# A change to a kernel

A Trainium2 kernel in raw Bass. Each change is traced through the code before it is run; then its result is given, and at the end why.

## The inputs

From the reference program:

~~~python
D_MODEL = 1024
BATCH = 1
SEQ = 256
DEPTH = 2
N_RET_HEADS = 4
RET_HEAD_DIM = 128
RET_WIDTH = N_RET_HEADS * RET_HEAD_DIM
POOL_WINDOWS = (2, 4, 8, 16)
POOL_GROUP_DIM = 128
POOL_WIDTH = len(POOL_WINDOWS) * POOL_GROUP_DIM
MIX_WIDTH = RET_WIDTH + POOL_WIDTH
IN_WIDTH = 4 * RET_WIDTH + POOL_WIDTH
CHUNK = 128
ROPE_BASE = 10000.0
CONV_WIDTH = 31
D_FF = -(-8 * D_MODEL // (3 * 256)) * 256
EPS = 1e-6
N_EVEN = (DEPTH + 1) // 2
N_ODD = DEPTH // 2
N_MIXERS = 2
CONV_WIDTH_2 = 3
HEAD_DIM = 64
N_Q_HEADS = D_MODEL // HEAD_DIM
N_KV_HEADS = 4
GROUP = N_Q_HEADS // N_KV_HEADS
WINDOW = 128
BLOCK = 128
D_FF_2 = ((8 * D_MODEL // 3 + 255) // 256) * 256
QKV_WIDTH = (N_Q_HEADS + 2 * N_KV_HEADS) * HEAD_DIM
N_CONV_LAYERS = (DEPTH + 1) // 2
N_ATTN_LAYERS = DEPTH // 2
_drawn_inputs = setup_inputs
def setup_inputs(seed=0):
    out = dict(first_inputs(seed))
    for name, value in second_inputs(seed + 1).items():
        if name != "x":
            out[name + "_2"] = value
    return out
def setup_inputs(seed=0):
    import zlib
    import numpy as np
    out = dict(_drawn_inputs(seed))
    spreads = {}
    factors = {'conv_b_pw1': 7.315,
     'conv_b_dw': 3.604,
     'conv_ln_b': 7.818,
     'conv_b_pw2': 4.713,
     'attn_q_gain_2': 5.508,
     'attn_k_gain_2': 7.588,
     'attn_sinks_2': 74.83}
    for name, (base, spread) in spreads.items():
        noise = np.random.default_rng([zlib.crc32(name.encode()), seed]).standard_normal(out[name].shape)
        drawn = base * np.exp(spread * noise) if base else spread * noise
        out[name] = __import__('jax').numpy.asarray(drawn.astype(out[name].dtype))
    for name, factor in factors.items():
        out[name] = (out[name] * factor).astype(out[name].dtype)
    return out
~~~

## The kernel

This version passes the check below. Parts that the changes do not touch are left out, as marked.

~~~python
from contextlib import ExitStack
import numpy as np
import concourse.bass as bass
from concourse import mybir
F32 = mybir.dt.float32
F32R = mybir.dt.float32r
I32 = mybir.dt.int32
ALU = mybir.AluOpType
ACT = mybir.ActivationFunctionType
AX = mybir.AxisListType
P = 128
D = 1024
T = 256
KD = D // P
# ... lines 15 to 38 left out
C_ID, C_DEC, C_NEG, C_COR = 0, 128, 128 + 1024, 1536
NCONST = 1600
V_TAPS, V_MASK, V_TURN = 0, 512, 528
NCONV = 656
# ... lines 43 to 118 left out
    before = {key: order[n - 4] if n >= 4 else (("s", 2, 0), ("x", 0, 0), ("x", 1, 0), ("w", 1, 0))[n]
              for n, key in enumerate(order)}
# ... lines 121 to 131 left out
        self.sem, self.n = sem, 0
# ... lines 133 to 136 left out
def model_kernel(nc, w, poolw, xT, pos, cols, rows, consts, convs, shifts, out):
    ctx = ExitStack()
    with ctx:
        def sb(name, shape, dt=F32):
            return ctx.enter_context(nc.sbuf_tensor(name, shape, dt))
        def sem(name):
            return ctx.enter_context(nc.semaphore(name))
# ... lines 144 to 153 left out
        cv = sb("cv", [P, NCONV])
# ... lines 155 to 162 left out
        st = sb("st", [P, 6, 2])
# ... lines 164 to 166 left out
        banks = ctx.enter_context(nc.psum_tensor("banks", [P, 8, 512], F32))
        ident = cst[:, C_ID:C_ID + P]
        s_first, s_raw = [sem(f"first{i}") for i in range(EARLY + 1)], [sem(f"raw{i}") for i in range(RAW)]
        s_x, s_cst, s_col0, s_col = [sem(f"x{i}") for i in range(4)], sem("cst"), sem("col0"), sem("col")
        s_row, s_pw, s_pos, s_out, s_cv = sem("row"), sem("pw"), sem("pos"), sem("out"), sem("cv")
# ... lines 172 to 194 left out
        def sync_program(e):
# ... lines 196 to 211 left out
            e.dma_start(cv[:, :], convs).then_inc(s_cv, 16)
            for c in range(6, w.shape[0]):
# ... lines 214 to 216 left out
                if u == KD - 3:
# ... lines 218 to 222 left out
                    e.wait_ge(s_conv, KD)
# ... lines 224 to 238 left out
        def early_hi(e, k):
            e.wait_ge(s_first[max(k // 2 + 1, min(k, 1)) if k else 0], 16)
            e.activation(early_half(hi_t, k), early_raw(k), ACT.Copy).then_inc(s_hi if k % 2 else s_hi_half, 1)
# ... lines 242 to 245 left out
        def split_hi(e, p):
# ... lines 247 to 249 left out
            e.activation(hi_t[:, p % RING, :], raw_of(p), ACT.Copy).then_inc(s_hi, 1)
# ... lines 251 to 265 left out
        def act_xh(e, i, k):
            if i:
                e.wait_ge(s_h, h_done(i, k))
            e.activation(xh[:, k, :], h[:, k, :], ACT.Copy, scale=gain(i, k)).then_inc(s_xh, 1)
# ... lines 270 to 300 left out
        def tile(e, g, dst, k, parts, first, last, arrives=None):
# ... lines 302 to 313 left out
            m = e.matmul(dst, lo_t[:, slot, c], parts[:, k, 0, :], start=False, stop=last, skip_group_check=True)
# ... lines 315 to 349 left out
        def strip(e, g, dsts, k, first, last, arrives=None):
            slot, r = piece(e, g)
            c = slice(r * P, (r + 4) * P)
            for i in range(2):
# ... lines 354 to 364 left out
                m = e.matmul(dsts[i], xh[:, k, t], lo_t[:, slot, c], start=False, stop=last, skip_group_check=True)
# ... lines 366 to 375 left out
        def pe_col_sums(e, i):
# ... lines 377 to 380 left out
            for n, sums in enumerate((ssum, ssum2)[:2 if i == 4 else 1]):
                for a in range(2):
                    c = 2 * n + a
                    m = e.transpose(ps[:, c * P:(c + 1) * P], sums[:, a * P:(a + 1) * P], ident)
            m.then_inc(s_col_sums, 1)
        def dve_mean(e, i):
            e.wait_ge(s_col_sums, i + 1)
            ps = banks[:, rms_bank(i), :]
            n = dv.mark(e.tensor_reduce(st[:, 0, :], by_half(ps[:, 0:T]), AX.X, ALU.add))
            if i == 4:
                n = dv.mark(e.tensor_reduce(st[:, 2, :], by_half(ps[:, T:2 * T]), AX.X, ALU.add))
            e.wait_ge(dv.sem, n)
            m = e.tensor_scalar(st[:, 0, :], st[:, 0, :], 1.0 / D, EPS, ALU.mult, ALU.add)
            if i == 4:
                m = e.tensor_scalar(st[:, 2, :], st[:, 2, :], 1.0 / D, None, ALU.mult)
            m.then_inc(s_mean, 1)
        def pool_pow(e, i):
            e.wait_ge(s_mean, i + 1)
            e.tensor_tensor(st[:, 1, :], st[:, 0, :], mh[:, 0:2], ALU.pow).then_inc(s_pow, 1)
        def spread_tokens(e, dst, row):
            for a in range(2):
                m = e.transpose(dst[:, a * P:(a + 1) * P], st[:, row, a:a + 1].broadcast_to([P, P]), ident)
# ... lines 403 to 425 left out
        def pe_ffn(e, f):
# ... lines 427 to 440 left out
            for n in range(KD):
                if n >= 3:
                    e.wait_ge(s_h, h_done(i + 1, n - 3))
                for first, last in ((0, 16), (16, KF)) if n == 0 else ((0, KF),):
                    broad_run(e, g0 + UP_TILES + KF * n + first, [DOWN_BANKS[n % 3]] * (last - first), range(first, last), f2,
# ... lines 446 to 513 left out
        def act_ffn(e, f):
            i, g0, s = 2 * f + 1, G_FFN[f], 2 * f + 1
            def high(u):
                e.wait_ge(s_gated, KF * f + u + 1)
                e.activation(fh[:, u, :], m_ring[u % 2], ACT.Copy).then_inc(s_fh, 1)
            def side(u):
# ... lines 520 to 522 left out
                e.activation(halves(b_ring[u % 2]), pair_of(u, 1), ACT.Copy).then_inc(s_side, 1)
# ... lines 524 to 559 left out
        def pe_out_blocks(e, s, g0, n_outer, order, first, last):
            for b in range(first, last):
# ... lines 562 to 602 left out
        def act_start(e):
            e.dma_start(col[:, 0:FIRST_COLS], cols[:, 0:FIRST_COLS]).then_inc(s_col0, 16)
            e.wait_ge(s_one, 1)
            e.activation(st[:, 5, 0:1], one[:, 0:1], ACT.Copy)
# ... lines 607 to 704 left out
        def pe_retention(e):
# ... lines 706 to 744 left out
            for pr in range(2):
                e.wait_ge(s_fl, f_done(0, 2 * pr + 1))
                for hd in (2 * pr, 2 * pr + 1):
                    for a in range(2):
                        e.wait_ge(s_on, a + 1)
                        m = e.transpose(banks[:, pr, (2 * (hd % 2) + a) * P:(2 * (hd % 2) + a + 1) * P],
                                        on[:, a, hd * P:(hd + 1) * P], ident)
# ... lines 752 to 770 left out
        def act_retention(e):
            hi_to(e, 51)
            e.activation(st[:, 5, 0:1], one[:, 0:1], ACT.Sin)
# ... lines 774 to 776 left out
            for u, c in zip(range(4), (51, 59, 67, 75)):
# ... lines 778 to 782 left out
                e.activation(tb[u % 2][0:64], ps[64:128], ACT.Copy)
                e.activation(tb[u % 2][64:128], ps[0:64], ACT.Copy).then_inc(s_swap, 1)
# ... lines 785 to 787 left out
            for half in range(2):
                hi_to(e, G_G + 12 + 12 * half)
                e.wait_ge(s_pp, half + 1)
                for a in range(2):
                    gi = 2 * half + a
                    e.activation(fh[:, 4 + gi, :], banks[:, half, a * T:(a + 1) * T], ACT.Copy,
# ... lines 794 to 802 left out
            for hd in range(4):
                e.wait_ge(s_o, hd + 1)
                e.activation(fh[:, hd, :], oT[:, hd, :], ACT.Copy).then_inc(s_fh, 1)
        def dve_retention(e):
# ... lines 807 to 823 left out
            def values(a):
                m = vm[:, 4 * a:4 * a + 4]
                n = dv.mark(e.tensor_reduce(m, by_head(banks[:, 4 + a, :]), AX.X, ALU.add))
                e.wait_ge(dv.sem, n)
                n = dv.mark(e.tensor_scalar(m, m, st[:, 1, a:a + 1], 1.0 / P, ALU.mult, ALU.mult))
                e.wait_ge(dv.sem, n)
                e.scalar_tensor_tensor(by_head(vt[:, a, :]), by_head(banks[:, 4 + a, :]), st[:, 1, a:a + 1],
# ... lines 831 to 867 left out
            window(2)
            lo_to(e, G_G + 12)
            masked(1)
            pooled_low(0)
            gates(0)
            window(3)
            lo_to(e, G_G + 20)
            masked(2)
            masked(3)
            gates(1)
            lo_to(e, G_G + 28)
            pooled_low(1)
            for a in range(2):
                e.wait_ge(s_osq, a + 1)
                n = dv.mark(e.tensor_reduce(gst[:, 4 * a:4 * a + 4], by_head(osq[a]), AX.X, ALU.add))
            e.wait_ge(dv.sem, n)
            e.tensor_scalar(gst[:, 0:8], gst[:, 0:8], 1.0 / P, EPS, ALU.mult, ALU.add).then_inc(s_gmean, 1)
            lo_to(e, G_MO + 4)
            e.wait_ge(s_gpow, 1)
            for a in range(2):
                e.tensor_tensor(by_head(on[:, a, :]), by_head(banks[:, 6 + a, :]), stretch(gst[:, 8 + 4 * a:12 + 4 * a], 2, P),
                                ALU.mult).then_inc(s_on, 1)
            lo_to(e, G_MO + 20)
            def low(hd):
                e.wait_ge(s_fh, f_done(0, 4 + hd))
                e.tensor_tensor(fl[:, hd, :], oT[:, hd, :], fh[:, hd, :].bitcast(F32), ALU.subtract).then_inc(s_fl, 1)
            for hd in range(4):
                e.wait_ge(s_turned, hd // 2 + 1)
                e.wait_ge(s_gs, hd // 2 + 1)
                e.scalar_tensor_tensor(oT[:, hd, :], banks[:, hd // 2, (hd % 2) * T:(hd % 2 + 1) * T], colv("ret_g", hd),
                                       gs[:, hd, :], ALU.mult, ALU.mult).then_inc(s_o, 1)
                if hd:
                    low(hd - 1)
            low(3)
            lo_to(e, G_MO + 32)
        def pool_retention(e):
            pl.mark(e.memset(up[:, :, 0:16], 0.0))
            pool_pow(e, 0)
            read = {0: 0, 1: 0}
            at = 0
            e.wait_ge(s_cst, 16)
            for gi in range(4):
                e.wait_ge(s_u, gi // 2 + 1)
                cur = up[:, gi, :]
                for s in range(gi + 1):
                    sh = 1 << s
                    low = 2 * sh - 1
                    dst = wide[at % 2]
                    if read[at % 2]:
                        e.wait_ge(s_y, read[at % 2])
                    e.wait_ge(pl.sem, pl.n)
                    pl.mark(e.tensor_tensor(dst[:, low:UPW], cur[:, low:UPW], cur[:, low - sh:UPW - sh], ALU.add))
                    read[at % 2] = 0
                    cur = dst
                    at += 1
                e.wait_ge(pl.sem, pl.n)
                e.tensor_tensor(cur[:, 16:32], cur[:, 16:32], cst[:, C_COR + 16 * gi:C_COR + 16 * gi + 16],
                                ALU.mult).then_inc(s_win, 1)
                read[(at - 1) % 2] = gi + 1
            e.wait_ge(s_gmean, 1)
            e.tensor_tensor(gst[:, 8:16], gst[:, 0:8], mh[:, 0:8], ALU.pow).then_inc(s_gpow, 1)
        US_C, SW, NU = 288, 144, 3
        ROW = 8 * SW
        u_r = [scratch(n * US_C, US_C) for n in range(NU)]
        C0 = NU * US_C
        ct_r = [scratch(C0 + n * 512, 512) for n in range(2)]
        cs_r = [scratch(C0 + 1024 + n * T, T) for n in range(2)]
        C1 = C0 + 1024 + 2 * T
        dw = scratch(C1, 8 * T).rearrange("p (a b) -> p a b", a=8)
        C2 = C1 + 8 * T
        NQ = 4
        dsq = scratch(C2, NQ * T).rearrange("p (a b) -> p a b", a=NQ)
        sum_q = scratch(C2 + NQ * T, T)
        C3 = C2 + (NQ + 1) * T
        NE, NS = 6, 6
        idle = f2[:, KD:KF, :, :].rearrange("p a b c -> p (a b c)").bitcast(F32)
        stack = [idle[:, n * 8 * SW:(n + 1) * 8 * SW].rearrange("p (g t) -> p g t", g=8) for n in range(NS)]
        diags = [scratch(C3 + n * PIECE, PIECE) for n in range(NE)]
        assert C3 + NE * PIECE <= SCR and NS * 8 * SW <= (KF - KD) * 2 * T
        crows = [sq[:, n, :] for n in range(2)]
# ... lines 948 to 959 stand in the diff
        def c_pair(u, half):
            return banks[:, CPAIRS[u % 3]:CPAIRS[u % 3] + 2, half * T:(half + 1) * T]
        def store_unit(e, u):
            e.wait_ge(s_cu, u + 1)
            kept = bass.AP(shifts, u * P * US_C, [[SW, P], [P * SW, 2], [1, SW]])
            to = s_late[u - KD + 3] if u >= KD - 3 else s_kept
            e.dma_start(kept, u_r[u % NU].rearrange("p (o t) -> p o t", o=2)).then_inc(to, 16)
        def load_stack(e, u):
            if u >= NS:
                e.wait_ge(s_conv, u - NS + 1)
            for o in range(2):
                again = bass.AP(shifts, u * P * US_C + o * P * SW, [[ROW, 16], [1, 4], [1, ROW - 4]])
                flat = stack[u % NS][64 * o:64 * o + 64, :, :].rearrange("p g t -> p (g t)")
                e.dma_start(flat[:, 0:ROW - 4], again).then_inc(s_stack[u % NS], 16)
        def send_unit(e, u):
            if u:
                e.wait_ge(s_kept, 16 * u)
            store_unit(e, u)
            if u:
                load_stack(e, u - 1)
        def pe_conformer(e):
            for u in range(KD):
                if u >= len(CPAIRS):
                    e.wait_ge(s_cup, u - len(CPAIRS) + 1)
                if u == 1:
                    pe_col_sums(e, 2)
                if u == 2:
                    pe_spread(e, 2)
                broad_run(e, G_PW1 + 16 * u, [CPAIRS[u % 3]] * KD + [CPAIRS[u % 3] + 1] * KD, [*range(KD), *range(KD)], x2, KD - 1,
                          (lambda k: x_of(2, k)) if u == 0 else None, LAST_LATE if u == 0 else range(2 * KD))
                if u == 4:
                    pe_conv(e, 0)
                    pe_conv(e, 1)
                if u == 5:
                    pe_turn(e, 0)
                    pe_turn(e, 1)
                if u == 6:
                    e.wait_ge(s_dw, 2)
                    plain(e, banks[:, CONV_BANKS[1], 0:T], one[:, :], dw[:, 0, :], True, False)
                    plain(e, banks[:, CONV_BANKS[1], 0:T], one[:, :], dw[:, 1, :], False, True).then_inc(s_cpart, 1)
            pe_conv(e, 2)
# ... lines 1001 to 1024 stand in the diff
            pe_out_blocks(e, 2, G_PW2, N_CONF, range(KD), 0, 8 * N_CONF)
            pe_out_rest(e, 2, G_PW2, N_CONF, range(KD))
        def pe_keep_warm(e, n):
            for _ in range(n):
                plain(e, banks[:, 1, 0:P], one[:, :], one[:, :])
        def pe_stat(e, dst, src, start, stop):
            for a in range(2):
                m = plain(e, dst[:, a:a + 1], src[:, a * P:(a + 1) * P], part[:, 0:1], start and a == 0, stop)
            return m
        def pe_conv(e, u):
            e.wait_ge(s_diag, u + 1)
            e.wait_ge(s_stack[u % NS], 32 * (u // NS + 1))
            if u == 2:
                e.wait_ge(s_dw, 1)
            if u == 3:
                e.wait_ge(s_shift, 1)
            if u in (4, 5):
# ... lines 1042 to 1059 stand in the diff
            def squares(first, n):
                if first == 0:
                    e.wait_ge(s_cen, 1)
                else:
                    e.wait_ge(s_dw, first + 1)
                if first >= NQ:
                    e.wait_ge(s_sumq, max(1, first - NQ))
                e.activation(dsq[:, first % NQ:first % NQ + n, :], dw[:, first:first + n, :], ACT.Square).then_inc(s_csq, 1)
            def conv_out(u):
                e.wait_ge(s_conv, u + 1)
                if u >= 2:
                    e.wait_ge(s_turned_c, u - 1)
                e.activation(crows[u % 2], banks[:, CONV_BANKS[u], 0:T], ACT.Copy).then_inc(s_crow, 1)
            for u in range(KD):
                c = G_PW1 + 16 * (u + 1)
                hi_to(e, c)
                e.wait_ge(s_tiles, upto(c - 1))
                if u:
                    e.wait_ge(s_cup, u)
                e.activation(halves(cb), c_pair(u, 1), ACT.Copy).then_inc(s_cside, 1)
                if u < KD - 1:
                    hi_to(e, c + 3)
                for v in ((), (0, 1))[u == 1] if u < 2 else (u,):
                    e.wait_ge(s_cscaled, v + 1)
                    if v >= 2:
                        e.wait_ge(s_cu, v - 1)
                    e.activation(cs_r[v % 2], ct_r[v % 2][:, T:2 * T], ACT.Sigmoid,
                                 bias=colv("b_pw1", 8 + v)).then_inc(s_sig, 1)
                if KD - 3 <= u < KD - 1:
                    store_unit(e, u)
                if u == 4:
                    conv_out(0)
                    conv_out(1)
                if u == 6:
                    hi_to(e, c + 11)
            conv_out(2)
            store_unit(e, KD - 1)
            conv_out(3)
            squares(0, 2)
            hi_to(e, G_PW2)
            conv_out(4)
            squares(2, 1)
            conv_out(5)
            squares(3, 1)
# ... lines 1104 to 1111 stand in the diff
            for j in range(KD):
                if j == 4:
                    hi_to(e, G_PW2 + 20)
                e.wait_ge(s_cn, j + 1)
                if j >= NQ:
                    e.wait_ge(s_fl, f_done(2, j - NQ))
                e.activation(dsq[:, j % NQ, :], dw[:, j, :], ACT.Silu, scale=colv("ln_g", j),
                             bias=colv("ln_b", j)).then_inc(s_cz, 1)
                e.wait_ge(s_cz, j + 1)
                e.activation(fh[:, j, :], dsq[:, j % NQ, :], ACT.Copy).then_inc(s_fh, 1)
        def dve_diagonals(e, u):
            if u >= NE:
                e.wait_ge(s_conv, u - NE + 1)
            by_tap = cv[:, V_TAPS + 64 * u:V_TAPS + 64 * u + 64]
            e.tensor_tensor(diags[u % NE].rearrange("p (a c) -> p a c", c=16), stretch(cv[:, V_MASK:V_MASK + 16], 1, 64),
                            stretch(by_tap, 2, 16), ALU.mult).then_inc(s_diag, 1)
        def dve_conformer(e):
            def add(u):
                e.wait_ge(s_cside, u + 1)
                if u >= 2:
                    e.wait_ge(s_cu, u - 1)
                e.tensor_tensor(halves(ct_r[u % 2]), c_pair(u, 0), halves(cb), ALU.add).then_inc(s_cup, 1)
            def scale(u):
                both = halves(ct_r[u % 2])
                e.wait_ge(s_cup, u + 1)
                if u < KD - 1:
                    e.tensor_tensor(both, both, stretch(rbc[:, :], 1, 2), ALU.mult).then_inc(s_cscaled, 1)
                    return
                e.tensor_tensor(both[:, 1, :], both[:, 1, :], rbc[:, :], ALU.mult).then_inc(s_cscaled, 1)
                n = dv.mark(e.tensor_tensor(both[:, 0, :], both[:, 0, :], rbc[:, :], ALU.mult))
                e.wait_ge(dv.sem, n)
            def glu(u):
                e.wait_ge(s_cpad, 1)
                e.wait_ge(s_sig, u + 1)
                e.wait_ge(s_cscaled, u + 1)
                if u >= NU:
                    e.wait_ge(s_kept, 16 * (u - NU + 1))
                assert u - NU < KD - 3
                def by_token(t):
                    return t.rearrange("p (j o) -> p o j", o=2)
                to = u_r[u % NU].rearrange("p (o j) -> p o j", o=2)[:, :, 15:15 + T // 2]
                e.scalar_tensor_tensor(to, by_token(ct_r[u % 2][:, 0:T]), colv("b_pw1", u), by_token(cs_r[u % 2]),
                                       ALU.add, ALU.mult).then_inc(s_cu, 1)
            def take(u):
                ps = banks[:, CONV_BANKS[u], 0:T].rearrange("p (o j) -> p j o", o=2)
                to = dw[:, u, :].rearrange("p (j o) -> p j o", o=2)
                e.wait_ge(s_turned_c, u + 1)
                if u < 2:
                    e.tensor_scalar(to, ps, colv("b_dw", u), None, ALU.add).then_inc(s_dw, 1)
                else:
                    by = shift.rearrange("p (j o) -> p j o", o=2)
                    e.scalar_tensor_tensor(to, ps, colv("b_dw", u), by, ALU.add, ALU.subtract).then_inc(s_dw, 1)
            def gather_d(u):
                e.wait_ge(s_dw, u + 1)
                e.wait_ge(s_sumd, u - 1)
                e.tensor_tensor(sum_d, sum_d, dw[:, u, :], ALU.add).then_inc(s_sumd, 1)
            def gather_q(u):
                e.wait_ge(s_csq, u)
                e.wait_ge(s_sumq, u - 1)
                e.tensor_tensor(sum_q, sum_q, dsq[:, u % NQ, :], ALU.add).then_inc(s_sumq, 1)
            lo_to(e, G_PW1 + 16)
            dve_mean(e, 2)
            add(0)
            lo_to(e, G_PW1 + 32)
            add(1)
            dve_rbc(e, 2)
            scale(0)
            scale(1)
            glu(0)
            glu(1)
            for u in range(2, KD):
                c = G_PW1 + 16 * (u + 1)
                lo_to(e, c)
                add(u)
                scale(u)
                if u < KD - 1:
                    lo_to(e, c + 3)
                glu(u)
                if u == 4:
                    dve_diagonals(e, 6)
                    dve_diagonals(e, 7)
                if u == 5:
                    take(0)
                    take(1)
                if u == 6:
                    e.wait_ge(s_cpart, 1)
                    e.tensor_scalar(shift, banks[:, CONV_BANKS[1], 0:T], 1.0 / (2 * P), None, ALU.mult).then_inc(s_shift, 1)
                    e.wait_ge(s_shift, 1)
                    e.tensor_tensor(dw[:, 0:2, :], dw[:, 0:2, :], stretch(shift, 1, 2), ALU.subtract).then_inc(s_cen, 1)
# ... lines 1201 to 1207 stand in the diff
                    e.wait_ge(s_csq, 1)
# ... lines 1209 to 1221 stand in the diff
            e.wait_ge(dv.sem, n)
            e.scalar_tensor_tensor(st[:, 0, :], banks[:, STAT_BANKS[1], 0:2], EPS, st[:, 4, :], ALU.add,
                                   ALU.subtract).then_inc(s_cmean, 1)
            for j in range(KD):
                if j == 4:
                    lo_to(e, G_PW2 + 20)
                e.wait_ge(s_csp, 1)
                n = dv.mark(e.tensor_tensor(dw[:, j, :], dw[:, j, :], banks[:, NORM_BANKS[0], 0:T], ALU.subtract))
                e.wait_ge(s_csp, 2)
                e.wait_ge(dv.sem, n)
                e.tensor_tensor(dw[:, j, :], banks[:, NORM_BANKS[1], 0:T], dw[:, j, :], ALU.mult).then_inc(s_cn, 1)
                if j:
                    low(e, j - 1)
            low(e, KD - 1)
        def low(e, j):
            e.wait_ge(s_fh, f_done(2, j))
            e.tensor_tensor(fl[:, j, :], dsq[:, j % NQ, :], fh[:, j, :].bitcast(F32), ALU.subtract).then_inc(s_fl, 1)
        def pool_conformer(e):
            e.wait_ge(s_fl, f_done(1, KF - 1))
            e.memset(scr[:, 0:NU * US_C], 0.0).then_inc(s_cpad, 1)
            pool_pow(e, 2)
            e.wait_ge(s_cmean, 1)
            e.tensor_tensor(st[:, 1, :], st[:, 0, :], mh[:, 0:2], ALU.pow).then_inc(s_cpow, 1)
        US = 8 + T
        su_r = [scratch(n * US, US) for n in range(2)]
        S0 = 2 * US
        sb_r = [scratch(S0 + n * T, T) for n in range(2)]
        sc_r = [scratch(S0 + 2 * T + n * T, T) for n in range(2)]
        sy_r = [scratch(S0 + 4 * T + n * T, T) for n in range(2)]
        r1b = scratch(SCR - T, T)
        s_spad, s_sc1, s_su, s_stap, s_sy, s_sgate, s_res = (
            sem("spad"), sem("sc1"), sem("su"), sem("stap"), sem("sy"), sem("sgate"), sem("res"))
        def pe_short(e):
            for u in range(16):
                j = u // 2
                n_banks = len(SHORT_BANKS)
                if u >= n_banks:
                    e.wait_ge(s_sc1 if u % 2 else s_su, (u - n_banks) // 2 + 1)
                for t in range(2 - u % 2):
                    for k in range(KD):
                        half, of = divmod(LAST_LATE[8 * t + k], KD) if u == 0 else (t, k)
                        c = 24 * j + 16 * (u % 2) + 8 * half + of
                        if c == 24:
                            pe_col_sums(e, 4)
                        if c == 48:
                            pe_spread(e, 4)
                        tile(e, G_CI + c, banks[:, SHORT_BANKS[u % n_banks], half * T:(half + 1) * T], of, x2,
                             of == 0 and (u > 0 or half == 0), of == KD - 1, x_of(4, of) if u == 0 else None)
            e.wait_ge(s_su, KD)
            e.wait_ge(s_sc1, KD - 1)
            pe_out_blocks(e, 4, G_CO, N_SHORT, range(KD), 0, 8 * N_SHORT)
            pe_out_rest(e, 4, G_CO, N_SHORT, range(KD))
        def short_c(u):
            return G_CI + max(24 * (u // 2) + (16, 24)[u % 2], 48)
        def act_short(e):
            for u in range(16):
                j = u // 2
                hi_to(e, short_c(u))
                if u % 2 == 0:
                    e.wait_ge(s_su, j + 1)
                    if j >= 2:
                        e.wait_ge(s_sgate, j - 1)
                    e.activation(sy_r[j % 2], su_r[j % 2][:, 6:6 + T], ACT.Copy, scale=colv("w_c3", j)).then_inc(s_stap, 1)
                else:
                    hi_to(e, short_c(u) + 3)
                    e.wait_ge(s_sgate, j + 1)
                    e.activation(fh[:, j, :], sc_r[j % 2], ACT.Copy).then_inc(s_fh, 1)
        def dve_short(e):
            lo_to(e, G_CI + 24)
            dve_mean(e, 4)
            lo_to(e, G_CI + 48)
            e.wait_ge(s_spread, RBC_AT[4] + 1)
            e.tensor_copy(r1b, banks[:, RMS_BANK, 0:T])
            n = dv.mark(e.tensor_copy(rbc[:, :], banks[:, RMS_BANK, T:2 * T]))
            e.wait_ge(dv.sem, n)
            e.tensor_tensor(rb2[:, :], rbc[:, :], rbc[:, :], ALU.mult).then_inc(s_rbc, 1)
            e.wait_ge(s_rbc, RBC_AT[4] + 1)
            for u in range(16):
                j = u // 2
                c = short_c(u)
# ... lines 1302 to 1327 left out
        def pool_short(e):
# ... lines 1329 to 1332 left out
            n = pl.mark(e.tensor_tensor(st[:, 3, :], st[:, 0, :], mh[:, 0:2], ALU.pow))
            e.wait_ge(pl.sem, n)
            n = pl.mark(e.tensor_tensor(st[:, 4, :], st[:, 3, :], st[:, 3, :], ALU.mult))
            e.wait_ge(pl.sem, n)
            n = pl.mark(e.tensor_tensor(st[:, 4, :], st[:, 4, :], st[:, 2, :], ALU.mult))
            e.wait_ge(pl.sem, n)
            n = pl.mark(e.tensor_scalar(st[:, 4, :], st[:, 4, :], EPS, None, ALU.add))
            e.wait_ge(pl.sem, n)
            n = pl.mark(e.tensor_tensor(st[:, 5, :], st[:, 4, :], mh[:, 0:2], ALU.pow))
            e.wait_ge(pl.sem, n)
            e.tensor_tensor(st[:, 1, :], st[:, 3, :], st[:, 5, :], ALU.mult).then_inc(s_pow, 1)
        A0 = 0
        qn = scratch(A0, 2 * D).rearrange("p (a b) -> p a b", a=2)
# ... lines 1346 to 1394 left out
        def pe_q_transposes(e, t):
            e.wait_ge(s_qn, (2, 4, 4, 6)[t])
            ps = att_bank(e, "t", t, 0)
            for g in range(2):
                for a in range(2):
                    tt = 2 * t + g
                    src = qn[:, a, tt * P:(tt + 1) * P] if tt < 6 else qv[:, a, (tt - 6) * P:(tt - 5) * P]
                    m = e.transpose(ps[:, (2 * g + a) * P:(2 * g + a + 1) * P], src, ident)
            m.then_inc(s_tq, 1)
        def pe_k_transposes(e):
            e.wait_ge(s_kd, 4)
            for half in range(2):
                ps = banks[:, 4 + half, :]
                for g in range(2):
                    for a in range(2):
                        n = 2 * half + g
                        m = e.transpose(ps[:, (2 * g + a) * P:(2 * g + a + 1) * P], kd[:, a, n * P:(n + 1) * P], ident)
                m.then_inc(s_tk, 1)
        def pe_att_scores(e, p):
# ... lines 1414 to 1416 left out
            bs = [att_bank(e, "s", p, odd) for odd in range(2)]
            for part in range(2):
                for odd in range(2):
                    r = slice(64 * odd, 64 * odd + 64)
                    if part == 0:
                        m = plain(e, bs[odd][:, 0:P], qT[r, p, 0:P], kT[r, g, 0:P])
                    else:
                        m = plain(e, bs[odd][:, P:3 * P], qT[r, p, P:T], kT[r, g, :])
            m.then_inc(s_sc, 1)
        def pe_weigh(e, p):
            e.wait_ge(s_div, p + 1)
            for odd in range(2):
                ps = att_bank(e, "w", p, odd)
                for part in range(3):
                    m = e.transpose(ps[:, part * P:(part + 1) * P], sc[p % 3][:, odd, 1 + part * P:1 + (part + 1) * P], ident)
                m.then_inc(s_tw, 1)
        def pe_values(e, p):
# ... lines 1434 to 1439 left out
            for n in range(3):
                for odd in range(2):
                    to = ps[64 * odd:64 * odd + 64, 0:P] if n == 0 else ps[64 * odd:64 * odd + 64, P:T]
                    m = e.matmul(to, vs[n // 2], pT[p % 2][:, odd, n * P:(n + 1) * P], start=n < 2, stop=n != 1,
                                 skip_group_check=True, tile_position=(0, 64 * odd))
# ... lines 1445 to 1472 left out
        def act_q_copy(e, t):
            e.wait_ge(s_tq, t + 1)
            e.activation(qT[:, 2 * t:2 * t + 2, :], halves(banks[:, ATT_BANK["t", t, 0], :]), ACT.Copy,
                         scale=qg).then_inc(s_qT, 1)
        def act_exps(e, p, part):
            s, nm, den = sc[p % 3], small[p % 3][:, 0:4], small[p % 3][:, 4:8]
            e.wait_ge(s_nm, 2 * p + part + 1)
            for odd in range(2):
                c = 2 * part + odd
                span = s[:, odd, 0:129] if part == 0 else s[:, odd, 129:386]
                m = e.activation(span, span, ACT.Exp, bias=nm[:, c:c + 1], accum_out=den[:, c:c + 1])
            m.then_inc(s_exp, 1)
        def act_weights(e, p):
            for odd in range(2):
                e.wait_ge(s_tw, 2 * p + odd + 1)
                if p >= 2:
                    e.wait_ge(s_val, p - 1)
                e.activation(pT[p % 2][:, odd, :], banks[:, ATT_BANK["w", p, odd], 0:384], ACT.Copy).then_inc(s_pT, 1)
        def act_values(e, p):
            e.wait_ge(s_val, p + 1)
            e.activation(fh[:, p, :], banks[:, ATT_BANK["v", p, 0], 0:T], ACT.Copy).then_inc(s_fh, 1)
        def act_attention(e):
            def strip_squares(c, bs):
                e.wait_ge(s_tiles, upto((G_S1, G_S2)[c] + 31))
                for a in range(2):
                    if c:
                        e.wait_ge(s_nms, 2 * c + a - 1)
                    e.activation(sqb[a], banks[:, bs[a], :], ACT.Square, scale=st[:, 1, a:a + 1]).then_inc(s_nsq, 1)
# ... lines 1501 to 1504 left out
            for half in range(2):
                e.wait_ge(s_tk, half + 1)
                e.activation(kT[:, 2 * half:2 * half + 2, :], halves(banks[:, 4 + half, :]), ACT.Copy,
# ... lines 1508 to 1521 left out
            e.activation(qv[:, 0, 256:512], banks[:, 0, 256:512], ACT.Copy, scale=st[:, 1, 0:1]).then_inc(s_vv[0], 1)
            e.activation(qv[:, 0, 0:256], banks[:, 0, 0:256], ACT.Copy, scale=st[:, 1, 0:1]).then_inc(s_qv[0], 1)
# ... lines 1524 to 1546 left out
        def dve_attention(e):
            def norm_mean(c, a, width):
                r = roots[c][:, 16 * a:16 * a + 16]
                e.wait_ge(s_nsq, 2 * c + a + 1)
                m = dv.mark(e.tensor_reduce(r[:, 0:width], heads(sqb[a][:, 0:64 * width]), AX.X, ALU.add))
                e.wait_ge(dv.sem, m)
                e.tensor_scalar(r[:, 0:width], r[:, 0:width], 1.0 / 64, EPS, ALU.mult, ALU.add).then_inc(s_nms, 1)
            def normed(c, a, dst, src, first, width):
                r = roots[c][:, 16 * a + 8 + first:16 * a + 8 + first + width]
                return e.scalar_tensor_tensor(dst, heads(src), st[:, 1, a:a + 1], stretch(r, 2, 64), ALU.mult, ALU.mult)
# ... lines 1557 to 1587 left out
            e.tensor_scalar(qv[:, 1, 256:512], banks[:, 1, 256:512], st[:, 1, 1:2], None, ALU.mult).then_inc(s_vv[1], 1)
            e.tensor_scalar(qv[:, 1, 0:256], banks[:, 1, 0:256], st[:, 1, 1:2], None, ALU.mult).then_inc(s_qv[1], 1)
# ... lines 1590 to 1610 left out
        def dve_softmax(e, p):
# ... lines 1612 to 1617 left out
            for odd in range(2):
                b = ATT_BANK["s", p, odd]
                slope = float(2.0 ** (-8.0 * (2 * p + odd + 1) / 16))
                m = e.scalar_tensor_tensor(s[:, odd, 1:385], negd, slope, banks[:, b, 0:384], ALU.mult, ALU.add)
# ... lines 1622 to 1624 left out
            e.tensor_reduce(nm[:, 0:2], s[:, :, 0:129], AX.X, ALU.max, negate=True).then_inc(s_nm, 1)
            e.tensor_reduce(nm[:, 2:4], s[:, :, 129:386], AX.X, ALU.max, negate=True).then_inc(s_nm, 1)
        def dve_divide(e, p):
# ... lines 1628 to 1631 left out
            for c in range(4):
                part, odd = c // 2, c % 2
                span = s[:, odd, 1:129] if part == 0 else s[:, odd, 129:385]
# ... lines 1635 to 1673 left out
        def _(e):
            e.memset(mh[:, :], -0.5).then_inc(s_mh, 1)
            e.memset(part[:, :], 1.0 / D).then_inc(s_part, 1)
# ... lines 1677 to 1725 left out
def kernel(**inputs):
# ... lines 1727 to 1776 left out
    turn = _np.zeros((4, 2, 16, 2, 4, 16), _np.float32)
    for q in range(4):
        for o in range(2):
            turn[q, o, :, o, q, :] = eye
    convs = _np.ascontiguousarray(_np.concatenate([taps, _np.tile(_np.repeat(eye, 4, axis=0), (2, 1)), turn.reshape(128, 128)], axis=1))
# ... lines 1782 to 1818 left out
~~~

## The check

Each version is built for the chip and then run in the instruction-level simulator with its race detector on. The run must end, and the outputs must be finite and agree with the reference within bounds. A version can fail by a data race, a semaphore race, a deadlock, NaN or inf, wrong values, a read of memory that it has not written, or a refusal by the build. The simulator fills memory that was never written with NaN and refuses most reads of bytes that still belong to an earlier tile.

## Change 1, to the kernel above

~~~diff
--- before.py
+++ after.py
@@ -948,12 +948,13 @@
         cb = pw[:, :, :].rearrange("p a b -> p (a b)")
         shift, sum_d = ssum2[:, :], rb2[:, :]
         CPAIRS = (0, 6, 4)
-        CONV_BANKS, STAT_BANKS, NORM_BANKS = (3, 2, 5, 4, 3, 2, 5, 4), (6, 0), (7, 0)
+        CONV_BANKS, STAT_BANKS, NORM_BANKS, SUM_BANK, LAST_HALF = (3, 2, 5, 4, 3, 2, 5, 4), (6, 0), (7, 0), 1, 7
         s_cpad, s_cside, s_cup, s_cscaled, s_sig = sem("cpad"), sem("cside"), sem("cup"), sem("cscaled"), sem("sig")
         s_cu, s_diag, s_conv, s_dw = sem("cu"), sem("diag"), sem("conv"), sem("dw")
         s_stack = [sem(f"stack{n}") for n in range(NS)]
         s_cpart, s_shift, s_csq, s_sums, s_cstat = sem("cpart"), sem("shift"), sem("csq"), sem("sums"), sem("cstat")
         s_cmean, s_cpow, s_cmu, s_csp, s_cn, s_cz = sem("cmean"), sem("cpow"), sem("cmu"), sem("csp"), sem("cn"), sem("cz")
+        s_conv_half, s_turned_d, s_cred = sem("conv_half"), sem("turned_d"), sem("cred")
         s_cen, s_sumd, s_sumq, s_kept = sem("cen"), sem("sumd"), sem("sumq"), sem("kept")
         s_crow, s_turned_c = sem("crow"), sem("turned_c")
         s_late = [sem(f"late{n}") for n in range(3)]
@@ -1001,24 +1002,24 @@
             for u in range(3, KD - 1):
                 pe_conv(e, u)
                 pe_turn(e, u - 1)
+            pe_turn(e, KD - 2)
             pe_conv(e, KD - 1)
             sums, squares = (banks[:, b, 0:2] for b in STAT_BANKS)
-            pe_turn(e, KD - 2)
             pe_turn(e, KD - 1)
-            pe_keep_warm(e, 2)
+            e.wait_ge(s_sumd, KD - 2)
+            for a in range(2):
+                m = e.transpose(banks[:, SUM_BANK, a * P:(a + 1) * P], sum_d[:, a * P:(a + 1) * P], ident)
+            m.then_inc(s_turned_d, 1)
             e.wait_ge(s_part, 1)
+            e.wait_ge(s_sumq, KD - 2)
+            pe_stat(e, squares, sum_q, True, False)
             e.wait_ge(s_dw, KD)
-            pe_stat(e, sums, dw[:, KD - 1, :], True, False)
-            e.wait_ge(s_sumd, KD - 2)
-            pe_stat(e, sums, sum_d, False, True).then_inc(s_cstat, 1)
+            pe_stat(e, sums, dw[:, KD - 1, :], True, True).then_inc(s_cstat, 1)
             e.wait_ge(s_csq, KD - 1)
-            pe_stat(e, squares, dsq[:, (KD - 1) % NQ, :], True, False)
-            e.wait_ge(s_sumq, KD - 2)
-            pe_stat(e, squares, sum_q, False, True).then_inc(s_cstat, 1)
-            pe_keep_warm(e, 2)
+            pe_stat(e, squares, dsq[:, (KD - 1) % NQ, :], False, True).then_inc(s_cstat, 1)
             e.wait_ge(s_cmu, 1)
             spread_tokens(e, banks[:, NORM_BANKS[0], :], 2).then_inc(s_csp, 1)
-            pe_keep_warm(e, 2)
+            pe_keep_warm(e, 3)
             e.wait_ge(s_cpow, 1)
             spread_tokens(e, banks[:, NORM_BANKS[1], :], 1).then_inc(s_csp, 1)
             pe_keep_warm(e, 7)
@@ -1042,18 +1043,25 @@
                 e.wait_ge(s_cup, 6)
             if u >= 6:
                 e.wait_ge(s_dw, u - 3)
+            if u == KD - 1:
+                e.wait_ge(s_cup, KD)
             for r in range(2):
                 for m in range(4):
                     for q in range(4):
-                        out_q = banks[32 * q:32 * q + 32, CONV_BANKS[u], r * P:(r + 1) * P]
+                        out_q = banks[32 * q:32 * q + 32, LAST_HALF if u == KD - 1 and r else CONV_BANKS[u], r * P:(r + 1) * P]
                         c = 32 * (4 * (4 * r + q) + m)
                         last = plain(e, out_q, diags[u % NE][:, c:c + 32], stack[u % NS][:, 4 * r + q, 4 * m:4 * m + P], m == 0, m == 3)
+                if u == KD - 1 and r == 0:
+                    last.then_inc(s_conv_half, 1)
             last.then_inc(s_conv, 1)
         def pe_turn(e, u):
-            e.wait_ge(s_crow, u + 1)
-            for odd in range(2):
-                turn = cv[:, V_TURN + 64 * odd:V_TURN + 64 * odd + 64]
-                for r in range(2):
+            for r in range(2):
+                if u < KD - 1:
+                    e.wait_ge(s_crow, u + 1)
+                else:
+                    e.wait_ge(s_crow, u + 1 + r)
+                for odd in range(2):
+                    turn = cv[:, V_TURN + 64 * odd:V_TURN + 64 * odd + 64]
                     m = plain(e, banks[64 * r:64 * r + 64, CONV_BANKS[u], odd * P:(odd + 1) * P], turn, crows[u % 2][:, r * P:(r + 1) * P])
             m.then_inc(s_turned_c, 1)
         def act_conformer(e):
@@ -1104,8 +1112,13 @@
             squares(4, 1)
             conv_out(6)
             squares(5, 1)
-            conv_out(7)
             squares(6, 1)
+            last = KD - 1
+            e.wait_ge(s_conv_half, 1)
+            e.wait_ge(s_turned_c, last - 1)
+            e.activation(crows[last % 2][:, 0:P], banks[:, CONV_BANKS[last], 0:P], ACT.Copy).then_inc(s_crow, 1)
+            e.wait_ge(s_conv, KD)
+            e.activation(crows[last % 2][:, P:T], banks[:, LAST_HALF, P:T], ACT.Copy).then_inc(s_crow, 1)
             squares(7, 1)
             e.activation(cs_r[0][:, 0:1], cs_r[0][:, 0:1], ACT.Silu)
             e.wait_ge(s_cstat, 1)
@@ -1201,7 +1214,7 @@
                     e.wait_ge(s_cen, 1)
                     e.tensor_tensor(sum_d, dw[:, 0, :], dw[:, 1, :], ALU.add).then_inc(s_sumd, 1)
             lo_to(e, G_PW2)
-            for u in range(2, KD - 2):
+            for u in range(2, KD - 1):
                 take(u)
                 gather_d(u)
                 if u == 2:
@@ -1209,13 +1222,13 @@
                     e.tensor_tensor(sum_q, dsq[:, 0, :], dsq[:, 1, :], ALU.add).then_inc(s_sumq, 1)
                 else:
                     gather_q(u - 1)
-            gather_q(KD - 3)
-            take(KD - 2)
+            gather_q(KD - 2)
             take(KD - 1)
-            gather_d(KD - 2)
-            gather_q(KD - 2)
+            e.wait_ge(s_turned_d, 1)
+            e.tensor_reduce(st[:, 5, :], banks[:, SUM_BANK, 0:T].rearrange("p (a b) -> p a b", a=2), AX.X, ALU.add).then_inc(s_cred, 1)
+            e.wait_ge(s_cred, 1)
             e.wait_ge(s_cstat, 1)
-            e.tensor_copy(st[:, 2, :], banks[:, STAT_BANKS[0], 0:2]).then_inc(s_cmu, 1)
+            e.scalar_tensor_tensor(st[:, 2, :], st[:, 5, :], 1.0 / D, banks[:, STAT_BANKS[0], 0:2], ALU.mult, ALU.add).then_inc(s_cmu, 1)
             e.wait_ge(s_cmu, 1)
             n = dv.mark(e.tensor_tensor(st[:, 4, :], st[:, 2, :], st[:, 2, :], ALU.mult))
             e.wait_ge(s_cstat, 2)
~~~

### Trace

1. Hunks in order.
- Names: SUM_BANK = 1, LAST_HALF = 7, semaphores s_conv_half, s_turned_d, s_cred.
- pe_conformer: turn 6 moves ahead of conv 7. sum_d is transposed into bank 1. The order of the statistic matmuls in banks 6 and 0 changes, and two warm runs on bank 1 disappear.
- pe_conv: unit 7 waits s_cup 8, puts r=1 in bank 7, and signals s_conv_half after r=0.
- pe_turn: the loops swap, and unit 7 waits s_crow 8 and then 9.
- act_conformer: squares(6) precedes the last copy, which is split in two.
- dve_conformer: the loop now covers u = 2..6. tensor_reduce writes st[:, 5, :], and st[:, 2, :] comes from scalar_tensor_tensor.

2. Is bank 7 free for conv 7? CPAIRS[7 % 3] gives banks 6 and 7 for projection unit 7. ACT reads half 1 and increments s_cside; add(7) waits for that, reads half 0, and brings s_cup to 8. The new `e.wait_ge(s_cup, KD)` asks for 8, so both reads are complete. Bank 4 was last the conv bank of unit 3: `e.wait_ge(s_dw, u - 3)` asks for 4, which is take(3). Both targets are free.

3. Can the first half copy collide? s_conv_half sits on the last r=0 matmul, and matmuls complete in issue order according to the Trainium skill's TensorE page. ACT then reads bank 4 columns 0:128 while PE writes bank 7 columns 128:256. These are different banks. The outer `last.then_inc(s_conv, 1)` attaches to the r=1 matmul, so s_conv still reaches 8. The second copy waits for 8 and reads bank 7, columns P:T, exactly what was written.

4. pe_turn counts. conv_out(0..6) gives s_crow 7. The two last copies give 8 and 9.
- Middle trip u=4: both r trips wait 5, as before; the writes to four disjoint regions only change order.
- u=7: r=0 waits 8, reads crows[1][:, 0:128], and writes bank 4 partitions 0..63. The only ACT read of bank 4 is complete at 8. The second copy, possibly in progress, reads bank 7 and writes crows[1][:, 128:256], so neither bytes nor bank meet.
- r=1 waits 9 and writes partitions 64..127.
All 256 columns of bank 4 are thus written before s_turned_c 8, which take(7) awaits. Columns 128:256 of bank 4 hold old data after conv 7, but nobody reads them before the turn. The plain calls form one matmul each, with the same arguments as before, so the swap breaks no accumulation.

5. crows[1] reuse: unit 5 used it. The first half copy waits s_turned_c `last - 1` = 6, so turn 5 is done. The second copy is later on ACT's queue and inherits that wait.

6. Does any cycle arise from moving turn 6 and squares(6)?
- ACT: squares(4) waits s_dw 5; take(4) needs turn 4, which PE issues after conv 5 and needs conv_out(4), already earlier. Closed.
- conv_out(6) needs s_conv 7 and s_turned_c 5: conv 6 precedes turn 5 on PE, and turn 4 supplies 5.
- Turn 6 needs s_crow 7 from conv_out(6), with nothing of conv 7 in its path.
- squares(5) needs s_dw 6 and s_sumq 1. squares(6) needs s_dw 7, take(6), which needs turn 6: available without the last copy.
- take(6) is preceded by gather_q(4), waiting s_csq 4, which is squares(4). Available.
- Turn 7 needs s_crow 9, after squares(6). squares(7) needs s_dw 8 from take(7), which waits turn 7. take(7) follows gather_q(6), waiting s_csq 6, which is squares(6). The chain runs forward.

7. Sum counts. s_sumd starts at 1; gather_d(2..6) takes it to 6, the KD - 2 that PE awaits. s_sumq becomes 1 at u=2; trips u=3..6 run gather_q(2..5), giving 5, and gather_q(6) gives 6. Each term 0..6 enters once, and unit 7 comes directly from dw and dsq. Slot reuse: squares(6) writes dsq slot 2 after s_sumq 2, which is gather_q(2); squares(7) writes slot 3 after s_sumq 3, gather_q(3). Correct.

8. Is bank 1 free and does it stay intact until DVE reads it? Its last content was projection unit 6, read before s_cup 7. The old warm calls would overwrite columns 0:128, but those preceding s_cmu are removed. The next is `pe_keep_warm(e, 3)`, after `e.wait_ge(s_cmu, 1)`; s_cmu comes from the DVE instruction behind the s_cred wait, so the reduction has ended. Meanwhile PE writes banks 0 and 6 only.

9. Reduction meaning: the transposes put tokens on partitions and channels on columns, with a the token half. Viewed as [P, 2, 128] and reduced over X it gives [P, 2]. `1.0 / D` scales it as part does for dw 7, whose two columns stand in bank 6. Their sum is the old mean. The operands are st in SBUF and one PSUM input, legal on VectorE, fp32 output in SBUF. The s_cred wait covers the same-engine dependency.

10. Are the statistic groups intact? Squares: sum_q with start clears bank 0 bits at a=0, and a=1 overwrites since its bit is clear. The sums matmuls start in bank 6, a different zero region, so bank 0's bits stay set. The last pe_stat with start False adds dsq 7 to both columns. In bank 6, a=0 starts and a=1 overwrites likewise. stop on a=0 followed by start=False on a=1 has no hardware effect; plain's group-check argument is in left-out lines. The former closing pe_stat calls also had stop on a=0 before a=1.

11. st row 5: printed earlier writers are ACT's one-column Copy and Sin, early phases that DVE has long passed through ACT semaphores; pool_short writes row 5 much later. ACT's dummy Silu here uses cs_r[0]. No overlap is visible in printed lines.

12. s_cstat: 1 is sums, 2 is squares, in the same order as before. DVE reads bank 6 at 1 while PE may write bank 0. The mean spread into bank 7 follows s_cmu, past s_dw 8 and thus past ACT's bank 7 copy. The power spread into bank 0 follows s_cpow, after DVE read the squares.

13. Three semaphores are added; the total cannot be formed from the printed lines. The dtype of rb2 is also unseen, though it already served as an fp32-style sum.

14. Weighing: no fault was found. The riskiest new access is bank 7 holding the r=1 half, closed by `e.wait_ge(s_cup, KD)`; next comes bank 1, protected by the s_cred and s_cmu order. What remains is a build check on semaphores, or a check of group flags in unseen lines. The forecast is that the version passes.

Verdict before the run: it passes the check (chance of passing: 88 in 100).

### Result

The version passed the check. It also gave the right result on a Trainium2 chip.

## Why change 1 passed

A near version failed with a data race:

~~~text
PsumBankConflict: PSUM bank conflict (core 0): Activation READ(banks) and the earlier PE WRITE(banks) both use PSUM bank 4, partitions 0-31, and nothing orders them: the earlier instruction is PE instruction #2284 and engine Activation is only synchronized with PE instructions through #2271.
Prior Instruction I-8900 :  PE Matmult out=[dt.float32@banks_set+2176:[[4096, 32], [1, 128]]] in=[dt.float32@f2_set+5836:[[11264, 128], [1, 128]], dt.float32@scr_set+7360:[[12190, 128], [1, 32]]] start_tensor_calc=False stop_tensor_calc=True tile_size=(128, 32) tile_position=(0, 0) 
[cut]
~~~

From that version to this one:

~~~diff
--- before.py
+++ after.py
@@ -949,5 +949,5 @@
         shift, sum_d = ssum2[:, :], rb2[:, :]
         CPAIRS = (0, 6, 4)
-        CONV_BANKS, STAT_BANKS, NORM_BANKS, SUM_BANK = (3, 2, 5, 4, 3, 2, 5, 4), (6, 0), (7, 0), 1
+        CONV_BANKS, STAT_BANKS, NORM_BANKS, SUM_BANK, LAST_HALF = (3, 2, 5, 4, 3, 2, 5, 4), (6, 0), (7, 0), 1, 7
         s_cpad, s_cside, s_cup, s_cscaled, s_sig = sem("cpad"), sem("cside"), sem("cup"), sem("cscaled"), sem("sig")
         s_cu, s_diag, s_conv, s_dw = sem("cu"), sem("diag"), sem("conv"), sem("dw")
@@ -1044,8 +1044,10 @@
             if u >= 6:
                 e.wait_ge(s_dw, u - 3)
+            if u == KD - 1:
+                e.wait_ge(s_cup, KD)
             for r in range(2):
                 for m in range(4):
                     for q in range(4):
-                        out_q = banks[32 * q:32 * q + 32, CONV_BANKS[u], r * P:(r + 1) * P]
+                        out_q = banks[32 * q:32 * q + 32, LAST_HALF if u == KD - 1 and r else CONV_BANKS[u], r * P:(r + 1) * P]
                         c = 32 * (4 * (4 * r + q) + m)
                         last = plain(e, out_q, diags[u % NE][:, c:c + 32], stack[u % NS][:, 4 * r + q, 4 * m:4 * m + P], m == 0, m == 3)
@@ -1117,5 +1119,5 @@
             e.activation(crows[last % 2][:, 0:P], banks[:, CONV_BANKS[last], 0:P], ACT.Copy).then_inc(s_crow, 1)
             e.wait_ge(s_conv, KD)
-            e.activation(crows[last % 2][:, P:T], banks[:, CONV_BANKS[last], P:T], ACT.Copy).then_inc(s_crow, 1)
+            e.activation(crows[last % 2][:, P:T], banks[:, LAST_HALF, P:T], ACT.Copy).then_inc(s_crow, 1)
             squares(7, 1)
             e.activation(cs_r[0][:, 0:1], cs_r[0][:, 0:1], ACT.Silu)
~~~

The easiest place to break is the early half copy. For conv 7, ACT waits only `e.wait_ge(s_conv_half, 1)`, signalled by the last r=0 matmul, and reads bank 4 while PE runs the 16 matmuls of r=1.

The near version left r=1 in bank 4. Its message names Activation READ against a PE write at `banks_set+2176`. 2176 = 4·512 + 128, so bank 4, column 128, partitions 0-31, the r=1, q=0 output; `start_tensor_calc=False stop_tensor_calc=True` fits m=3. Counting from #2271 as the last r=0 matmul, m=3, q=0 is the 13th of r=1: #2284, as printed. The ACT instruction is not named; it is likely the copy of columns 0:P. The columns are disjoint, yet the message and the Trainium skill's PSUM page both count by bank and partition quadrant.

Here `LAST_HALF if u == KD - 1 and r else CONV_BANKS[u]` sends r=1 to bank 7, and the second copy reads `banks[:, LAST_HALF, P:T]` after `e.wait_ge(s_conv, KD)`. Bank 7 held projection unit 7; `e.wait_ge(s_cup, KD)` ensures that it has been read. The turn writes bank 4 only after s_crow 8, when the bank 4 copy has ended, while the second copy may still read bank 7.

The trace in hindsight. The forecast was right. Steps 2, 3 and 4 decided it: bank 7 free at s_cup 8, the two halves in different banks, the turn's first half after s_crow 8. Recounted, s_crow ends at 9, s_sumd and s_sumq at 6, s_csq at 7.

Step 10 left `plain` unseen, step 11 inferred the order of the early row 5 writers, and step 13 left open the semaphore total and the dtype of rb2. The build and the check raised no objection to any of them, and the chip result was right.

To carry over. When a PSUM result is released to another engine in halves, check that the producer's remaining writes go to another bank (or other quadrants), not merely other columns, and that the new bank's last readers are waited for.
